# A change to a kernel

A Trainium2 kernel in raw Bass. Each change is traced through the code before it is run; then its result is given, and at the end why.

## The inputs

From the reference program:

~~~python
D_MODEL = 1024
BATCH = 1
SEQ = 256
DEPTH = 2
HEAD_DIM = 64
A_Q_HEADS = 8
A_KV_HEADS = 2
A_BLOCK = 128
WINDOW = 128
ROPE_THETA = 10000.0
B_HEADS = 8
GRID_W = 64
NA_MAX_KH = 8
NA_KW = 16
NA_QBLOCK_W = 16
NA_SPAN_W = 2 * NA_KW
A_Q_DIM = A_Q_HEADS * HEAD_DIM
A_KV_DIM = A_KV_HEADS * HEAD_DIM
B_DIM = B_HEADS * HEAD_DIM
ATTN_IN = A_Q_DIM + 2 * A_KV_DIM + 3 * B_DIM
ATTN_OUT = A_Q_DIM + B_DIM
SSM_D_INNER = 2 * D_MODEL
SSM_HEAD_DIM = 64
SSM_HEADS = SSM_D_INNER // SSM_HEAD_DIM
SSM_GROUPS = 8
SSM_STATE = 128
SSM_CONV = 5
SSM_CHUNK = 128
SSM_CONV_DIM = SSM_D_INNER + 2 * SSM_GROUPS * SSM_STATE
SSM_IN = SSM_D_INNER + SSM_CONV_DIM + 2 * SSM_HEADS
D_FF = 4 * D_MODEL
DN_ALPHA = (2 * DEPTH) ** 0.25
DN_BETA = (8 * DEPTH) ** -0.25
LN_EPS = 1e-5
RMS_EPS = 1e-5
NEG_INF = -1e30
N_ATTN_LAYERS = (DEPTH + 1) // 2
N_SSM_LAYERS = DEPTH // 2
EPS = 1e-6
BLOCK_Q = 128
RET_HEADS = 4
RET_DK = 64
RET_DV = 128
RET_CHUNK = 128
FOX_HEADS = 4
FOX_DH = 128
MLA_HEADS = 4
def setup_inputs(seed=0):
    out = dict(first_inputs(seed))
    for name, value in second_inputs(seed + 1).items():
        if name != "x":
            out[name + "_2"] = value
    return out
def setup_inputs(seed=0):
    import zlib
    import numpy as np
    out = dict(_drawn_inputs(seed))
    spreads = {}
    factors = {'attn_sink': 8.0,
     'attn_rpb': 5.934,
     'ssm_conv_b': 3.34,
     'ssm_D': 3.925,
     'mla_q_norm_g_2': 8.0,
     'mla_kv_norm_g_2': 5.379,
     'gate_b_2': 8.0,
     'router_grp_b_2': 5.941,
     'router_exp_b_2': 8.0}
    for name, (base, spread) in spreads.items():
        noise = np.random.default_rng([zlib.crc32(name.encode()), seed]).standard_normal(out[name].shape)
        drawn = base * np.exp(spread * noise) if base else spread * noise
        out[name] = __import__('jax').numpy.asarray(drawn.astype(out[name].dtype))
    for name, factor in factors.items():
        out[name] = (out[name] * factor).astype(out[name].dtype)
    return out
~~~

## The kernel

This version passes the check below. Parts that the changes do not touch are left out, as marked.

~~~python
from contextlib import ExitStack
import numpy as np
import concourse.bass as bass
from concourse import mybir
F32 = mybir.dt.float32
I32 = mybir.dt.int32
ALU = mybir.AluOpType
ACT = mybir.ActivationFunctionType
AX = mybir.AxisListType.X
P = 128
T = 256
D = 1024
NEG = -1e30
NRING = 4
SLAB = 4096
# ... lines 16 to 26 left out
    def at(self, *key):
        if self.counting:
            return []
        return self.known[key]
class Counted:
    def then_inc(self, sem, n=1):
        return self
# ... lines 34 to 39 left out
class Engine:
# ... lines 41 to 45 left out
    def wait_ge(self, *events):
        need = {}
        for ev in events:
            for sem, value in ev if isinstance(ev, list) else [ev] if ev else []:
                need[sem] = max(need.get(sem, 0), value)
        for sem, value in need.items():
            if self.past.get(sem, 0) < value:
                self.past[sem] = value
                self.e.wait_ge(self.sems[sem], value)
    def then_inc(self, ins, *keys):
        self.n[self.sem] = self.n.get(self.sem, 0) + 1
        ins.then_inc(self.sems[self.sem], 1)
        ev = (self.sem, self.n[self.sem])
        for key in keys:
            self.board.put(key if isinstance(key, tuple) else (key,), ev)
        return ev
# ... lines 62 to 65 left out
        for key in keys:
            self.board.put(key if isinstance(key, tuple) else (key,), ev)
        return ev
    def mm(self, o, lhsT, rhs, start, stop):
        return self.e.matmul(o, lhsT=lhsT, rhs=rhs, start=start, stop=stop, skip_group_check=True)
    def act(self, o, i, func, bias=0.0, scale=1.0, acc=None):
        if acc is None:
            return self.e.activation(o, i, func, bias=bias, scale=scale)
        return self.e.activation(o, i, func, bias=bias, scale=scale, accum_out=acc)
    def ts(self, o, i, s1, s2, op0, op1=None):
        if s2 is None:
            return self.e.tensor_scalar(o, i, s1, None, op0)
        return self.e.tensor_scalar(o, i, s1, s2, op0, op1)
    def stt(self, o, i0, s, i1, op0, op1):
        return self.e.scalar_tensor_tensor(out=o, in0=i0, scalar=s, in1=i1, op0=op0, op1=op1)
    def tt(self, o, a, b, op):
        return self.e.tensor_tensor(o, a, b, op)
    def cp(self, o, i):
        if self.name == "act":
            return self.e.copy(o, i)
        return self.e.tensor_copy(o, i)
    def red(self, o, i, op):
        return self.e.tensor_reduce(o, i, AX, op)
    def recip(self, o, i):
        return self.e.reciprocal(o, i)
class Places:
# ... lines 92 to 98 left out
    def take(self, key, hold=False):
# ... lines 100 to 107 left out
    def drop(self, key):
        self.turn.append(self.home[key])
# ... lines 110 to 113 left out
        self.ap, self.size, self.pos = ap, size, 0
    def get(self, *shape):
        n = 1
        for s in shape:
            n *= s
        a = self.ap[:, self.pos:self.pos + n]
        self.pos += n
        assert self.pos <= self.size, (self.pos, self.size)
        if len(shape) == 2:
            a = a.rearrange("p (a b) -> p a b", a=shape[0])
        if len(shape) == 3:
            a = a.rearrange("p (a b c) -> p a b c", a=shape[0], b=shape[1])
        return a
def build(nc, d, out, consts):
    with ExitStack() as ctx:
        board = Board()
        at = board.at
        def sb(name, shape, dt=F32):
            return ctx.enter_context(nc.sbuf_tensor(name, shape, dt))
        psb = [ctx.enter_context(nc.psum_tensor(f"ps{i}", [P, 512], F32))[:, :] for i in range(8)]
        banks = Places(psb)
        ringt = sb("ring", [P, NRING * SLAB])
        X = sb("X", [P, 2, D])[:, :, :]
        XTGB = sb("XTGB", [P, SLAB])[:, :]
        XT = XTGB[:, 0:2048].rearrange("p (c t) -> p c t", c=8)
        GB = XTGB[:, 2048:SLAB].rearrange("p (a f) -> p a f", a=2)
        small = sb("small", [P, 512])[:, :]
        C = {}
# ... lines 142 to 147 left out
        ASZ = 32072
        TOP = ASZ - 3 * SLAB
        arena = Arena(sb("arena", [P, ASZ])[:, :], ASZ)
        arena.pos = ASZ - sum(consts[name] for name in FIRST)
# ... lines 152 to 164 left out
        for e in ("pe", "act", "dve", "pool"):
            for st in STAGES:
                sems[f"{e}_{st}"] = ctx.enter_context(nc.semaphore(f"s_{e}_{st}"))
# ... lines 168 to 178 left out
        def load(sp, key, src, kc, n, hold=False):
# ... lines 180 to 184 left out
        def slab(sp, key, name, off, kc, n, hold=False):
            load(sp, key, d[name][off:off + P * kc * n].rearrange("(p f) -> p f", p=P), kc, n, hold)
        def slabs_in_halves(sp, keys, name, offs, kc, n, by_chunk, sem):
            place = {}
            for h in range(2):
                for j, (key, off) in enumerate(zip(keys, offs)):
# ... lines 191 to 200 left out
                    else:
                        hs = slice(h * n // 2, (h + 1) * n // 2)
# ... lines 203 to 220 left out
        def bank(pe, *key, hold=False):
            i, was = banks.take(key, hold)
            if was is not None:
                pe.wait_ge(at("read", *was))
            return psb[i]
        def ps_of(*key):
            return banks.of(key)
        def bcast(src):
            return src.partition_broadcast(P)
        def gemm_t1(pe, key, s, n, t, ready=None, kcs=8, xt=XT, mid=None):
# ... lines 231 to 240 left out
        def gemm_t(pe, key, s, n, by_t=None, kcs=8, xt=XT):
            for t in range(2):
                gemm_t1(pe, key, s, n, t, by_t[t] if by_t else None, kcs, xt)
        def gemm_f(pe, key, s, nf, kcs=8, xt=XT, also=None, mid=None):
# ... lines 245 to 266 left out
        def turned(e, key, t, dst, n, done):
# ... lines 268 to 273 left out
        def keep_clock(pe, key, n):
            for i in range(n):
                ps = bank(pe, "idle", key, i)
                pe.then_inc(pe.mm(ps, C["ident"], C["tri"], True, True), ("read", "idle", key, i))
# ... lines 278 to 282 left out
        def rows_turned_act(act, n, t, g, b, *events):
            act.wait_ge(at("xt", n, t, 0), *events)
            for c in range(4):
                ins = act.act(XT[:, c, t * P:(t + 1) * P], ps_of("xt", n, t, 0)[:, c * P:(c + 1) * P], ACT.Identity,
                              scale=g[:, c:c + 1], bias=b[:, c:c + 1])
# ... lines 288 to 337 left out
        def rstd(pool, o, before, *done):
# ... lines 339 to 402 left out
        arena.pos = 0
# ... lines 404 to 439 left out
        def attn_pe(pe):
# ... lines 441 to 520 left out
            def between(what):
                for j in what:
                    if j < 10:
                        proj(j)
                    else:
                        out_a(j - 10)
# ... lines 527 to 543 left out
        def attn_act(act):
# ... lines 545 to 579 left out
            def between(what):
                for j in what:
                    if j < 10:
                        proj(j)
# ... lines 584 to 673 left out
        def ada_dve(v, l, n, acc, ab, between=None):
# ... lines 675 to 696 left out
        def ada_b_pool(pool, l, ab):
            rows = d["ada_b"][12 * l:12 * l + 12, :].rearrange("(r j) n -> j r n", j=4)
# ... lines 699 to 942 left out
        arena.pos = 0
# ... lines 944 to 955 left out
        dmod = [nc.dram_tensor(f"mod{l}", (12, 512), F32).ap() for l in range(2)]
        def keep_mod(pool, l):
            pool.wait_ge(at("modc", l))
            rows = dmod[l].rearrange("(r j) n -> j r n", j=4)
# ... lines 960 to 1000 left out
        arena.pos = 0
# ... lines 1002 to 1014 left out
        arena.pos = s_pos
# ... lines 1016 to 1082 left out
        def ssm_pe(pe):
            pe.stage("ssm")
            def turn_x(g):
                for t in range(2):
                    ps = bank(pe, "sx", t, g)
                    pe.wait_ge(at("xc", 2 * g), at("xc", 2 * g + 1))
                    for j in range(4):
                        ins = pe.e.transpose(ps[:, j * P:(j + 1) * P], xcT[:, 4 * g + j, t * P:(t + 1) * P], C["ident"])
                    pe.then_inc(ins, ("sx", t, g))
# ... lines 1092 to 1248 left out
        def ssm_dve(v):
# ... lines 1250 to 1299 left out
            def least(i):
# ... lines 1301 to 1357 left out
        arena.pos = 0
        C["dmask"] = arena.get(consts["dmask"])
        f_at = arena.pos
        arena.pos = SLAB
# ... lines 1362 to 1366 left out
        GATE = {2: arena.ap[:, ASZ - D:ASZ], 5: arena.get(D)}
# ... lines 1368 to 1370 left out
        arena.pos = xbase + 12 * T
# ... lines 1372 to 1383 left out
        arena.pos = xbase
        hX[1] = [arena.get(4, P) for _ in range(4)]
        arena.pos = TOP + 2 * SLAB
        hS[1] = [arena.get(4, T) for _ in range(3)]
        assert arena.pos <= ASZ - D
        rs2 = small[:, 60:62]
# ... lines 1390 to 1392 left out
        def rms_var(v, n, t):
            v.wait_ge(at("sq", n, t))
            v.then_inc(v.ts(rs2[:, t:t + 1], rs2[:, t:t + 1], 1.0 / D, 1e-6, ALU.mult, ALU.add), ("var", n, t))
        def rms_rows(e, n, t, hh, x, c0=0, c1=8):
# ... lines 1397 to 1484 left out
        arena.pos = xbase
# ... lines 1486 to 1498 left out
        arena.pos = after_misc
# ... lines 1500 to 1516 left out
        arena.pos = after_misc
# ... lines 1518 to 1524 left out
        arena.pos = keep
        m_bufs = att_bufs()
        arena.pos = max(att_end, arena.pos)
# ... lines 1528 to 1540 left out
        arena.pos = work
        mg = arena.get(8, T)
        sq_out = arena.ap[:, arena.pos:arena.pos + D]
        m_t = [arena.get(2, T) for _ in range(2)]
        m_o = [arena.get(512) for _ in range(2)]
# ... lines 1546 to 1627 left out
        def slab_results(v, l, k, r):
            c11, c12, c21, c22 = block_parts(l, k)
            done = block_done(l, k)
# ... lines 1631 to 1726 left out
        def branch_results(v, l, br, between):
            c = branch_parts(XT if br else mg)
            c11, c12, c21, c22 = c
            gate = branch_parts(gT[:, br * 8:br * 8 + 8, :])
# ... lines 1731 to 1784 left out
        def causal_pe(pe, l, br, h, what, v_, bufs):
# ... lines 1786 to 1793 left out
            else:
                ps = bank(pe, "cv", *k, h)
                pe.wait_ge(at("cpt", *k, h), at("v", *k))
                hs = slice(h * P, h * P + P)
# ... lines 1798 to 1847 left out
        def mix_pe(pe, l, nn):
# ... lines 1849 to 1865 left out
            ob = [bank(pe, "ro", l, t, hold=True) for t in range(2)]
            for i in range(2):
# ... lines 1868 to 1876 left out
                for h in (2 * i, 2 * i + 1):
                    gap(h)
                    s_ = r_s[h % 2]
                    hs = slice(h * P, h * P + P)
# ... lines 1881 to 1929 left out
            for t in range(2):
# ... lines 1931 to 1934 left out
                pe.then_inc(ins, ("qp", l, t), *([("free", ("wq", l))] if t else []))
# ... lines 1936 to 1944 left out
            for t in range(2):
# ... lines 1946 to 1948 left out
                pe.then_inc(ins, ("vm", l, t), *([("free", ("wkv", l))] if t else []))
# ... lines 1950 to 1980 left out
            ws = [weights(("ow", l, n)) for n in range(2)]
            ps = bank(pe, "rc", l)
            pe.wait_ge(at("rwg", l))
            pe.then_inc(pe.mm(ps[:, 0:36], C["ones"], rsum, True, True), ("rc", l))
# ... lines 1985 to 2022 stand in the diff
                s, r = divmod(n, 4)
                if r == 0:
                    slab_first(act, l, OF_GATE[s])
                elif s:
                    for j in ((0, 1), (2,), (3,))[r - 1]:
                        gate_out(4 * s - 4 + j)
            def gate_out(q):
                act.wait_ge(at("gsum", l, q // 4), at("hgb", l))
                act.then_inc(act.act(gT[:, q, :], gT[:, q, :], ACT.Tanh, bias=gb[:, q:q + 1], scale=0.5), ("gate", l, q))
            act.wait_ge(at("misc", l, 0))
            act.then_inc(act.cp(misc[:, 0, :], ps_of("misc", l, 0)[:, 0:452]), ("misc ready", l), ("read", "misc", l, 0))
            slab_first(act, l, 0)
            slab_first(act, l, 1)
            for t in range(2):
                turned(act, ("rqT", l), t, rqT, 2, ("rT", l))
# ... lines 2038 to 2052 left out
            for t in range(2):
                act.wait_ge(k)
                k = act.then_inc(act.act(sq_q, misc[:, t, 4:260], ACT.Square, acc=rs_q[:, t:t + 1]), ("mq sq", l))
            k = None
            for t in range(2):
                act.wait_ge(k)
                k = act.then_inc(act.act(sq_k, misc[:, t, 260:388], ACT.Square, acc=rs_k[:, t:t + 1]), ("mkv sq", l))
# ... lines 2060 to 2072 left out
            for h in range(0, 4, 2):
                act.wait_ge(at("qn", l, h))
                act.then_inc(act.act(qnT[:, h:h + 2, :], two(ps_of("qn", l, h)), ACT.Copy, scale=MS), ("mla ready", l),
                             ("read", "qn", l, h))
            act.wait_ge(at("kn", l, 0))
            act.then_inc(act.cp(knT[:, 0:2, :], two(ps_of("kn", l, 0))), ("mla ready", l), ("read", "kn", l, 0))
            act.wait_ge(at("vm", l, 0))
            act.then_inc(act.cp(vM[:, 0, :], ps_of("vm", l, 0)), ("v", 2, l), ("read", "vm", l, 0))
# ... lines 2081 to 2094 left out
                gate_out(q)
            for br in BR_BLOCKS:
                branch_first(act, l, br)
            x_turned(act, l, 0, 0)
            act.wait_ge(at("rows", nn + 1, 0))
# ... lines 2100 to 2109 stand in the diff
                gain_dve(v, 1)
            def gates(q):
                slab_results(v, l, OF_GATE[q // 4], q % 4)
                for k, part in SUMS.get(q, ()):
                    slab_sums(v, l, k, part)
            v.wait_ge(at("gate_b", l), at("XT", nn, 1))
            v.then_inc(v.ts(gb, gb, 0.5, None, ALU.mult), ("hgb", l))
            k = None
            v.wait_ge(at("rope2"))
            for t in range(2):
                if t:
                    x_sums(v, l, nn)
                    for part in range(3):
                        slab_sums(v, l, 0, part)
# ... lines 2124 to 2128 left out
            v.then_inc(v.cp(misc[:, 1, :], ps_of("misc", l, 1)[:, 0:452]), ("misc ready", l), ("read", "misc", l, 1))
# ... lines 2130 to 2159 left out
            v.then_inc(v.ts(rs8, mv8[:, :, 1], 1.0, 1e-6, ALU.mult, ALU.add), ("rvar", l))
# ... lines 2161 to 2238 left out
            v.then_inc(v.cp(knT[:, 2:4, :], two(ps_of("kn", l, 2))), ("mla ready", l), ("read", "kn", l, 2))
            v.wait_ge(at("vm", l, 1))
            v.then_inc(v.cp(vM[:, 1, :], ps_of("vm", l, 1)), ("v", 2, l), ("read", "vm", l, 1))
# ... lines 2242 to 2274 left out
            k = v.then_inc(v.stt(g, g, 1.0, rgain[:, l, :], ALU.add, ALU.mult))
            v.wait_ge(k)
            v.then_inc(v.tt(rwg, rw, g.unsqueeze(2).to_broadcast([P, 8, 36]), ALU.mult), ("rwg", l))
            k = v.then_inc(v.tt(rws, rw, rcol[l][:, 0, :].unsqueeze(2).to_broadcast([P, 8, 36]), ALU.mult))
            v.wait_ge(k)
            v.then_inc(v.red(rsum, rws.rearrange("p c e -> p e c"), ALU.add), ("rwg", l))
            for fp in range(4):
                m_, t_ = mg[:, 2 * fp:2 * fp + 2, :], m_t[fp % 2]
                g_ = gT[:, 16 + 2 * fp:18 + 2 * fp, :]
                v.wait_ge(at("br", l, 2, fp), at("gate", l, 16 + 2 * fp), at("gate", l, 17 + 2 * fp))
                k = v.then_inc(v.stt(t_, g_, 1.0, two(ps_of("br", l, 2, fp)), ALU.add, ALU.mult), ("read", "br", l, 2, fp))
                v.wait_ge(k, at("mg 1", l, fp // 2 * 2), at("mg 1", l, fp // 2 * 2 + 1))
                v.then_inc(v.tt(m_, m_, t_, ALU.add), ("mg", l, fp), ("free", ("extra", l)))
            v.wait_ge(at("MOD", l, 2))
            v.wait_ge(at("rc", l), at("router_b"))
            v.then_inc(v.tt(rbias[:, l, :], rbias[:, l, :], ps_of("rc", l)[:, 0:36], ALU.add), ("rbias", l), ("read", "rc", l))
# ... lines 2291 to 2316 stand in the diff
            if l:
                gate_rows(pool, 1, 2, at("free", last_over_gate[0]))
                gate_rows(pool, 1, 5, at("xy ready", 0, NP - 1, 1))
                pool.wait_ge(at("free", last_over_mask[0]))
                pool.landed(pool.e.dma_start(C["dmask"], d["const_dmask"]), "dmask", ("dmask", 1))
# ... lines 2322 to 2326 left out
            rstd(pool, rs8, at("rvar", l), ("rrstd", l))
            pool.wait_ge(at("yT", l, 0))
            pool.landed(pool.e.dma_start(fbb, bcast(d["fox_fb"][l:l + 1, :])), "fox_fb", ("fox_fb", l))
            rstd(pool, rs_q, at("mq var", l), ("mq rstd", l))
            rstd(pool, rs_k, at("mkv var", l), ("mkv rstd", l))
            rms_pool(pool, nn + 1)
        arena.pos = xbase + 2 * SLAB
        cw = arena.get(2, 2, 32)
        code, wc = cw[:, :, 0, :], cw[:, :, 1, :]
        mgm = arena.get(2, 36)
        msk, gm = mgm[:, :, 0:32], mgm[:, :, 32:36]
        gcode = arena.get(2, 4)
        lg = arena.get(2, 36)
        m1, sel = arena.get(2, 8), arena.get(2, 8)
        pg, pgs = arena.get(2, P), arena.get(2, P)
        pgt = arena.get(T)
        cs = arena.get(2, 8)
        psel = arena.get(P)
        pw = arena.get(P)
        pwt2 = arena.get(2 * P)
        pwt = [pwt2[:, k * P:(k + 1) * P] for k in range(2)]
        xr = arena.get(D)
        xg = arena.get(8, P)
        xr_q = xr.rearrange("p (c q) -> p c q", c=8)
        x_s = x_h = arena.get(512)
        x_y = arena.get(D)
        x_ht_at = arena.pos
        x_ht = arena.get(4, P)
        assert arena.pos <= TOP
# ... lines 2356 to 2361 stand in the diff
        ptok = {NP - 2: pg.rearrange("p t s -> p (t s)"), NP - 1: pwt2}
        def general_views():
            w1, w3, w2 = slots[0:3]
            return (w1.rearrange("p (c n) -> p c n", c=8), w3.rearrange("p (c n) -> p c n", c=8),
                    w2.rearrange("p (c n) -> p c n", c=4))
# ... lines 2367 to 2381 left out
        def general_pe(pe, l):
            w1v, w3v, w2v = general_views()
            pe.wait_ge(at("gen rows", l))
# ... lines 2385 to 2505 left out
        def moe_pool(pool, l, nn):
            pool.stage(f"moe{l}")
            pool.wait_ge(at("rows", nn - 1, 0), at("rows", nn - 1, 1))
            pool.landed(pool.e.dma_start(dkeep[l], X), "keep", ("keep", l))
            if l == 0:
                pool.landed(pool.e.dma_start(gb, d["gate_b"][P:2 * P, :]), "gate_b", ("gate_b", 1))
            else:
                pool.wait_ge(at("free", last_over_gate[l]))
                pool.landed(pool.e.dma_start(GATE[2], bcast(d["final_g"][0:1, :])), "gb", ("gb", "final"))
            general(pool, l, flag_reg(pool, l), general_pool)
# ... lines 2516 to 2533 stand in the diff
                ps = bank(pe, name, l, g)
                pe.wait_ge(at("pg", l, g), at("code", l) if name == "gc" else at("wc", l))
                if name == "gcw":
                    pe.wait_ge(at("code", l))
                k = {"gc": slice(0, 1), "gw": slice(1, 2), "gcw": slice(0, 2)}[name]
                for t in range(2):
                    ins = pe.mm(ps[:, 0:16].rearrange("p (k e) -> p k e", k=2)[:, k, :], pg[:, t, :],
                                cw[:, t, k, 8 * g:8 * g + 8], t == 0, t == 1)
                pe.then_inc(ins, (name, l, g))
            def turn_g(g):
                ps = bank(pe, "pgt", l, g)
                for t in range(2):
                    ins = pe.e.transpose(ps[:, t * P:(t + 1) * P], pg[:, t, :], C["ident"])
                pe.then_inc(ins, ("pgt", l, g))
            def gather(i, c0):
                pe.wait_ge(at("psel", l, i), at("xr ready", l, i // 4, 0), at("xr ready", l, i // 4, 1))
# ... lines 2550 to 2552 left out
                pe.then_inc(ins, ("xg", l, i, c0))
            def turn_w(i):
                ps = bank(pe, "pw", l, i)
                pe.wait_ge(at("pw", l, i))
                if i not in ptok:
                    ins = pe.e.transpose(ps[:, 0:P], pw, C["ident"])
                else:
                    pe.wait_ge(at("pgt ready", l, NG - 1))
                    ins = pe.mm(ps[:, 0:T], pw, pgt, True, True)
                pe.then_inc(ins, ("pwt", l, i))
            def inner(i, nm):
# ... lines 2564 to 2566 left out
                for c in range(8):
                    pe.wait_ge(at("xg ready", l, i, c // 4 * 4 if i else c // 2 * 2))
                    if c == 4 and i == NP - 1 and nm == "exp_w3":
                        pe.wait_ge(at("w half", (nm, l, i, 0)), at("w half", (nm, l, i, 1)))
# ... lines 2571 to 2573 left out
                    if c == 3 and i == 0:
                        pe.then_inc(ins, ("free half", (nm, l, i, 0)), ("free half", (nm, l, i, 1)))
                pe.then_inc(ins, (nm, l, i), ("free", (nm, l, i, 0)), ("free", (nm, l, i, 1)))
# ... lines 2577 to 2582 left out
            def outer(i):
# ... lines 2584 to 2586 left out
                def part(f, n):
# ... lines 2588 to 2591 left out
                if i < NP - 1:
# ... lines 2593 to 2595 left out
                    pe.then_inc(ins, ("xy", l, i, 0), ("xy", l, i, 1), ("free", ("exp_w2", l, i, 0)),
                                ("free", ("exp_w2", l, i, 1)))
                else:
                    for n in range(2):
                        if n:
                            pe.wait_ge(at("w half", ("exp_w2", l, i, 0)), at("w half", ("exp_w2", l, i, 1)))
# ... lines 2602 to 2605 left out
                        pe.then_inc(ins, ("xy", l, i, n), *([("free", ("exp_w2", l, i, j)) for j in range(2)] if n else []))
# ... lines 2607 to 2614 left out
            def scatter(g):
                for n in range(2):
                    pe.wait_ge(at("pgt ready", l, g), at("yg", l, g, n))
                    for t in range(2):
                        ps = bank(pe, "xo", l, g, t, n)
                        pe.then_inc(pe.mm(ps, pgt[:, t * P:(t + 1) * P], x_y[:, n * 512:(n + 1) * 512], True, True),
                                    ("xo", l, g, t, n))
            def to_tokens(i, n, ts_):
                g = NG + i - (NP - 2)
                pe.wait_ge(at("pwt ready", l, i), at("xy ready", l, i, n))
                for t in ts_:
# ... lines 2626 to 2637 stand in the diff
            for i in range(NP):
                inner(i, "exp_w1")
                if i == 0:
                    group_cols(0, "gw")
                    for t in range(2):
                        ins = pe.mm(rank[:, 64:100], C["ones"], mgm[:, t, :], t == 0, t == 1)
                    pe.then_inc(ins, ("counts", l))
                    banks.drop(("rank", l))
# ... lines 2646 to 2649 left out
                elif i % 4 == 3 and i + 1 < NP:
                    for n in range(2):
                        group_rows(i // 4 + 1, n)
# ... lines 2653 to 2689 left out
        def moe_act(act, l, nn):
            act.stage(f"moe{l}")
            def turned_x(i):
                for c0 in (0, 4) if i else (0, 2, 4, 6):
                    act.wait_ge(at("xg", l, i, c0))
# ... lines 2695 to 2699 left out
                    act.then_inc(ins, ("xg ready", l, i, c0), ("read", "xg", l, i, c0))
            def group_rows(g):
                for n in range(2):
                    act.wait_ge(at("xr", l, g, n))
                    if g:
                        act.wait_ge(at("xg", l, 4 * g - 1, 4))
                    act.then_inc(act.cp(xr_q[:, :, n * 64:(n + 1) * 64],
                                        ps_of("xr", l, g, n).rearrange("p (q c) -> p c q", c=8)), ("xr ready", l, g, n),
                                 ("read", "xr", l, g, n))
# ... lines 2709 to 2712 left out
            for i in range(NP):
# ... lines 2714 to 2723 left out
                act.then_inc(act.cp(x_ht, ps_of("xht", l, i).rearrange("p (a b) -> p a b", a=4)),
# ... lines 2725 to 2730 left out
            if l == 0:
                square_act(act, nn, 0, hrows, X, *av_done(l, 0))
                rms_rows(act, nn, 0, hrows, X, 4, 8)
                square_act(act, nn, 1, hrows, X, *av_done(l, 1))
                for t in range(2):
                    rms_turned_act(act, 1, nn, t)
        def moe_dve(v, l, nn):
# ... lines 2738 to 2775 stand in the diff
                v.wait_ge(at(name, l, g))
                k = {"gc": slice(0, 1), "gw": slice(1, 2), "gcw": slice(0, 2)}[name]
                v.then_inc(v.cp(cs[:, k, :], ps_of(name, l, g)[:, 0:16].rearrange("p (k e) -> p k e", k=2)[:, k, :]),
                           *([("gc in", l, g)] if name != "gw" else []), *([("gw in", l, g)] if name != "gc" else []),
                           ("read", name, l, g))
            def group_turned(g):
                v.wait_ge(at("pgt", l, g))
# ... lines 2783 to 2801 stand in the diff
                if i >= 1:
                    v.wait_ge(at("xg", l, i - 1, 4 if i > 1 else 6), at("pw", l, i - 1))
                v.then_inc(v.tt(psel.rearrange("p (e s) -> p e s", e=2),
                                C["iota"][:, 0:CAP].unsqueeze(1).to_broadcast([P, 2, CAP]),
                                cs[:, 0, j:j + 2].unsqueeze(2).to_broadcast([P, 2, CAP]), ALU.is_equal), ("psel", l, i))
            def weigh(i):
                j = 2 * (i % 4)
                v.wait_ge(at("psel", l, i), at("gw in", l, i // 4))
                if i >= 1:
                    v.wait_ge(at("pwt", l, i - 1))
                v.then_inc(v.tt(pw.rearrange("p (e s) -> p e s", e=2), psel.rearrange("p (e s) -> p e s", e=2),
                                cs[:, 1, j:j + 2].unsqueeze(2).to_broadcast([P, 2, CAP]), ALU.mult), ("pw", l, i))
            def weights_turned(i):
                v.wait_ge(at("pwt", l, i))
                if i in ptok:
                    if i == NP - 1:
                        v.wait_ge(at("xc", l, i - 2, 1))
                    v.then_inc(v.cp(ptok[i], ps_of("pw", l, i)[:, 0:T]), ("pwt ready", l, i), ("read", "pw", l, i))
                    return
                if i >= 2:
                    v.wait_ge(at("xc", l, i - 2, 1))
# ... lines 2823 to 2829 stand in the diff
            v.then_inc(v.tt(ex[:, :, 4:12], sel, bc2(s4[:, :, 1:2], 8), ALU.subtract), ("ex", l))
            v.wait_ge(at("exp ex", l))
            v.then_inc(v.red(s4[:, :, 3:4], ex[:, :, 0:4], ALU.add))
            k = v.then_inc(v.red(s4[:, :, 4:5], ex[:, :, 4:12], ALU.add))
            v.wait_ge(k)
# ... lines 2835 to 2838 left out
            k = v.then_inc(v.tt(pr_, pr_, m1, ALU.mult))
            v.wait_ge(k)
            k = v.then_inc(v.red(s4[:, :, 7:8], pr_, ALU.add))
# ... lines 2842 to 2848 left out
            v.then_inc(v.tt(four(wc), per_group(gm), per_expert(pr_), ALU.mult), ("wc", l))
            def group_sum(g, n):
                v.wait_ge(at("xc", l, LAST[g], n), at("MOD", l, 5))
                v.then_inc(v.tt(x_y[:, n * 512:(n + 1) * 512], ys[n], GATE[5][:, n * 512:(n + 1) * 512], ALU.mult),
# ... lines 2853 to 2860 left out
            def rows_out(i, n):
                hs = slice(n * 512, (n + 1) * 512)
# ... lines 2863 to 2878 left out
            v.then_inc(v.red(small[:, 170:171], ps[:, 64:96], ALU.max), ("read", "rank", l))
            k = v.then_inc(v.red(small[:, 172:173], ps[:, 96:100], ALU.max), ("read", "rank", l))
            v.wait_ge(k)
            k = v.then_inc(v.stt(small[:, 170:171], small[:, 172:173], CAP / P, small[:, 170:171], ALU.mult, ALU.max))
# ... lines 2883 to 2936 left out
        def end_dve(v):
            v.stage("end")
            for t in range(2):
                rms_var(v, 9, t)
                v.wait_ge(at("rstd", 9, t), at("gb", "final"))
                for n in range(2):
                    hs = slice(n * 512, (n + 1) * 512)
                    v.then_inc(v.stt(X[:, t, hs], X[:, t, hs], rs2[:, t:t + 1], GATE[2][:, hs], ALU.mult, ALU.mult),
                               ("out", t, n))
        def end_sp(sp):
            for t in range(2):
                for n in range(2):
                    hs = slice(n * 512, (n + 1) * 512)
# ... lines 2950 to 3033 left out
def constants():
# ... lines 3035 to 3056 left out
    for h in range(4):
        lg = np.log1p(-np.exp2(-5.0 - h))
# ... lines 3059 to 3061 left out
        m1 = np.where(q1 >= i, np.exp(lg * np.maximum(q1 - i, 0)), 0.0)
# ... lines 3063 to 3157 left out
~~~

## The check

Each version is built for the chip and then run in the instruction-level simulator with its race detector on. The run must end, and the outputs must be finite and agree with the reference within bounds. A version can fail by a data race, a semaphore race, a deadlock, NaN or inf, wrong values, a read of memory that it has not written, or a refusal by the build. The simulator fills memory that was never written with NaN and refuses most reads of bytes that still belong to an earlier tile.

## Change 1, to the kernel above

~~~diff
--- before.py
+++ after.py
@@ -1985,38 +1985,69 @@
             def turn_x(t, n):
                 turn(pe, ("xr", l, n), t, lambda c: X[:, t, n * 512 + c * P:n * 512 + (c + 1) * P], 4,
                      at("rows half", nn + 1, t, n))
-            def router(t, n):
-                ps = ps_of("rt", l, t) if n else bank(pe, "rt", l, t, hold=True)
-                pe.wait_ge(at("xrT", l, t, n))
-                for c in range(4 * n, 4 * n + 4):
+            def router(t, c0, c1):
+                ps = ps_of("rt", l, t) if c0 else bank(pe, "rt", l, t, hold=True)
+                for c in range(c0, c1):
+                    pe.wait_ge(at("xrT", l, t, c))
                     ins = pe.mm(ps[:, 0:36], XT[:, c, t * P:(t + 1) * P], rwg[:, c, :], c == 0, c == 7)
-                if n:
+                if c1 == 8:
                     pe.then_inc(ins, ("rt", l, t), *([("free", ("router", l))] if t else []))
                     banks.drop(("rt", l, t))
-            def out(t, n, **between):
-                ps = bank(pe, "ob", l, t, n)
+            def turn_pair(c0):
+                ps = bank(pe, "xr pair", l, c0)
+                pe.wait_ge(at("rows part", nn + 1, c0))
+                for c in range(c0, c0 + 2):
+                    ins = pe.e.transpose(ps[:, (c - c0) * P:(c - c0 + 1) * P], X[:, 1, c * P:(c + 1) * P], C["ident"])
+                pe.then_inc(ins, ("xr pair", l, c0))
+            def out(t, n, h=None, **between):
+                ps = bank(pe, "ob", l, t, n) if h is None else bank(pe, "ob quarter", l, h)
+                a, b = (0, 512) if h is None else (256 * h, 256 * h + 256)
                 pe.wait_ge(at("w", ("ow", l, n)))
                 for c in range(8):
                     if f"before_{c}" in between:
                         between[f"before_{c}"]()
                     pe.wait_ge(at("mg", l, c // 2))
-                    ins = pe.mm(ps, mg[:, c, t * P:(t + 1) * P], ws[n][:, c, :], c == 0, c == 7)
-                pe.then_inc(ins, ("ob", l, t, n), *([("free", ("ow", l, n))] if t else []))
+                    ins = pe.mm(ps[:, 0:b - a], mg[:, c, t * P:(t + 1) * P], ws[n][:, c, a:b], c == 0, c == 7)
+                if h is None:
+                    pe.then_inc(ins, ("ob", l, t, n), *([("free", ("ow", l, n))] if t else []))
+                else:
+                    pe.then_inc(ins, ("ob quarter", l, h), ("free", ("ow", l, n)))
+            def group_rank():
+                ps = bank(pe, "grank", l, hold=True)
+                pe.wait_ge(at("gm", l, 0))
+                pe.mm(ps[:, 0:4], C["lt"], gm[:, 0, :], True, True)
+                pe.then_inc(pe.mm(ps[:, 4:8], C["ones"], gm[:, 0, :], True, False), ("grank", l, 0))
+            def expert_rank():
+                ps = bank(pe, "rank", l, hold=True)
+                pe.wait_ge(at("msk", l, 0))
+                pe.mm(ps[:, 0:32], C["lt"], msk[:, 0, :], True, True)
+                pe.then_inc(pe.mm(ps[:, 32:64], C["ones"], msk[:, 0, :], True, False), ("rank", l, 0))
+            def first_rows(n):
+                ps = bank(pe, "xr", l, 0, n, hold=True)
+                pe.wait_ge(at("pgs", l, 0, 0))
+                pe.mm(ps, pgs[:, 0, :], X[:, 0, n * 512:(n + 1) * 512], True, False)
             out(0, 0)
             out(0, 1, before_4=lambda: turn_x(0, 0))
-            out(1, 0, before_3=lambda: turn_x(0, 1), before_6=lambda: router(0, 0))
-            out(1, 1, before_2=lambda: router(0, 1), before_4=lambda: turn_x(1, 0))
-            router(1, 0)
-            keep_clock(pe, ("rows", l), 1)
-            turn_x(1, 1)
-            keep_clock(pe, ("turned", l), 1)
-            router(1, 1)
+            out(1, 0, before_3=lambda: turn_x(0, 1), before_6=lambda: router(0, 0, 4))
+            out(1, 1, 0, before_2=lambda: router(0, 4, 8), before_6=lambda: turn_x(1, 0))
+            out(1, 1, 1, before_4=group_rank, before_7=lambda: router(1, 0, 4))
+            turn_pair(4)
+            expert_rank()
+            first_rows(0)
+            router(1, 4, 6)
+            turn_pair(6)
+            first_rows(1)
+            router(1, 6, 8)
             keep_clock(pe, ("logits", l), 1)
         def x_turned(e, l, t, n):
             e.wait_ge(at("xr", l, n, t, 0))
             ins = e.cp(XT[:, 4 * n:4 * n + 4, t * P:(t + 1) * P],
                        ps_of("xr", l, n, t, 0).rearrange("p (a b) -> p a b", a=4))
-            e.then_inc(ins, ("xrT", l, t, n), ("read", "xr", l, n, t, 0))
+            e.then_inc(ins, *[("xrT", l, t, c) for c in range(4 * n, 4 * n + 4)], ("read", "xr", l, n, t, 0))
+        def pair_turned(e, l, c0):
+            e.wait_ge(at("xr pair", l, c0))
+            ins = e.cp(XT[:, c0:c0 + 2, P:T], ps_of("xr pair", l, c0)[:, 0:256].rearrange("p (a b) -> p a b", a=2))
+            e.then_inc(ins, ("xrT", l, 1, c0), ("xrT", l, 1, c0 + 1), ("read", "xr pair", l, c0))
         def mix_act(act, l, nn):
             act.stage(f"mix{l}")
             def gap(n):
@@ -2100,10 +2131,12 @@
             k = act.then_inc(act.act(sq_out, X[:, 0, :], ACT.Square, acc=rs2[:, 0:1]), ("sq", nn + 1, 0))
             x_turned(act, l, 0, 1)
             x_turned(act, l, 1, 0)
-            for n in range(2):
-                act.wait_ge(at("rows half", nn + 1, 1, n), k)
-                act.then_inc(act.act(sq_out[:, n * 512:(n + 1) * 512], X[:, 1, n * 512:(n + 1) * 512], ACT.Square, scale=1.0 / 32,
-                                     acc=small[:, 171:172] if n else rs2[:, 1:2]), ("sq", nn + 1, 1))
+            for c0, c1, total in ((0, 4, rs2[:, 1:2]), (4, 6, small[:, 171:172]), (6, 8, small[:, 174:175])):
+                if c0 == 4:
+                    pair_turned(act, l, 4)
+                act.wait_ge(at("rows part", nn + 1, c0), k)
+                act.then_inc(act.act(sq_out[:, c0 * P:c1 * P], X[:, 1, c0 * P:c1 * P], ACT.Square, scale=1.0 / 32, acc=total),
+                             ("sq part", nn + 1, c0))
         def mix_dve(v, l, nn):
             v.stage(f"mix{l}")
             if l == 0:
@@ -2291,26 +2324,35 @@
             def logits(t):
                 v.wait_ge(at("rt", l, t), at("rbias", l), at("rstd", nn + 1, t))
                 v.then_inc(v.stt(lg[:, t, :], ps_of("rt", l, t)[:, 0:36], rs2[:, t:t + 1], rbias[:, l, :], ALU.mult,
-                                 ALU.add), ("lg", l), ("read", "rt", l, t))
-            for t in range(2):
-                for n in range(2):
-                    o = m_o[n]
-                    hs = slice(n * 512, (n + 1) * 512)
-                    v.wait_ge(at("ob", l, t, n))
-                    k = v.then_inc(v.stt(o, ps_of("ob", l, t, n), 0.5, GATE[2][:, n * 512:(n + 1) * 512], ALU.mult,
-                                         ALU.mult),
-                                   ("read", "ob", l, t, n), *([("free", ("gate row", l))] if t and n else []))
-                    v.wait_ge(k)
-                    v.then_inc(v.tt(X[:, t, hs], X[:, t, hs], o, ALU.add), ("rows", nn + 1, t),
-                               ("rows half", nn + 1, t, n))
-                if t:
-                    x_turned(v, l, 1, 1)
-                    logits(0)
-                if t == 0:
-                    rms_var(v, nn + 1, 0)
-                else:
-                    v.wait_ge(at("sq", nn + 1, 1))
-                    v.then_inc(v.ts(rs2[:, 1:2], rs2[:, 1:2], small[:, 171:172], 1e-6, ALU.add, ALU.add), ("var", nn + 1, 1))
+                                 ALU.add), ("lg", l, t), ("read", "rt", l, t))
+            def add_out(t, c0, c1, key):
+                hs = slice(c0 * P, c1 * P)
+                o = m_o[c0 // 4][:, c0 % 4 * P:c0 % 4 * P + (c1 - c0) * P]
+                v.wait_ge(at(*key))
+                k = v.then_inc(v.stt(o, ps_of(*key)[:, 0:(c1 - c0) * P], 0.5, GATE[2][:, hs], ALU.mult, ALU.mult),
+                               ("read", *key), *([("free", ("gate row", l))] if t and c1 == 8 else []))
+                v.wait_ge(k)
+                v.then_inc(v.tt(X[:, t, hs], X[:, t, hs], o, ALU.add), ("rows", nn + 1, t),
+                           ("rows part", nn + 1, c0) if t else ("rows half", nn + 1, t, c0 // 4),
+                           *([("rows half", nn + 1, t, 0)] if t and c0 == 0 else []))
+            for n in range(2):
+                add_out(0, 4 * n, 4 * n + 4, ("ob", l, 0, n))
+            rms_var(v, nn + 1, 0)
+            add_out(1, 0, 4, ("ob", l, 1, 0))
+            logits(0)
+            best_group(v, l, 0)
+            beaten_experts(v, l, 0)
+            add_out(1, 4, 6, ("ob quarter", l, 0))
+            first_places(v, l, nn + 1, 0)
+            best_experts(v, l, 0)
+            first_selector(v, l, 0)
+            add_out(1, 6, 8, ("ob quarter", l, 1))
+            expert_places(v, l, 0)
+            v.wait_ge(at("sq part", nn + 1, 0), at("sq part", nn + 1, 4))
+            k = v.then_inc(v.ts(rs2[:, 1:2], rs2[:, 1:2], small[:, 171:172], 1e-6, ALU.add, ALU.add))
+            pair_turned(v, l, 6)
+            v.wait_ge(k, at("sq part", nn + 1, 6))
+            v.then_inc(v.ts(rs2[:, 1:2], rs2[:, 1:2], small[:, 174:175], None, ALU.add), ("var", nn + 1, 1))
             logits(1)
         def mix_pool(pool, l, nn):
             pool.stage(f"mix{l}")
@@ -2356,6 +2398,48 @@
         arena.pos = x_ht_at
         ex, tm = arena.get(2, 12), arena.get(2, 32)
         pr_, s4 = arena.get(2, 8), arena.get(2, 16)
+        beat4, beat8 = arena.get(16), arena.get(256)
+        worse = arena.get(32)
+        assert arena.pos <= TOP
+        def best_group(v, l, t):
+            x, w = lg[:, t, 0:4], beat4.rearrange("p (a b) -> p a b", a=4)
+            least = C["beats"].rearrange("p (a b) -> p a b", a=8)[:, 0:4, 0:4]
+            v.wait_ge(at("lg", l, t))
+            k = v.then_inc(v.tt(w, x.unsqueeze(1).to_broadcast([P, 4, 4]), x.unsqueeze(2).to_broadcast([P, 4, 4]), ALU.subtract))
+            v.wait_ge(k)
+            k = v.then_inc(v.tt(w, w, least, ALU.is_gt))
+            v.wait_ge(k)
+            k = v.then_inc(v.red(gm[:, t, :], w, ALU.add))
+            v.wait_ge(k)
+            v.then_inc(v.ts(gm[:, t, :], gm[:, t, :], 0.5, None, ALU.is_lt), ("gm", l, t), ("gm", l))
+        def beaten_experts(v, l, t):
+            x = lg[:, t, 4:36].rearrange("p (g e) -> p g e", g=4)
+            w = beat8.rearrange("p (g a b) -> p g a b", g=4, a=8)
+            least = C["beats"].rearrange("p (a b) -> p a b", a=8)
+            k = v.then_inc(v.tt(w, x.unsqueeze(2).to_broadcast([P, 4, 8, 8]), x.unsqueeze(3).to_broadcast([P, 4, 8, 8]),
+                                ALU.subtract))
+            v.wait_ge(k)
+            v.then_inc(v.tt(w, w, least.unsqueeze(1).to_broadcast([P, 4, 8, 8]), ALU.is_gt), ("beat8", l, t))
+        def first_places(v, l, n, t):
+            v.wait_ge(at("grank", l, t), at("gm", l, t), at("rstd", n, t))
+            k = v.then_inc(v.stt(gcode[:, t, :], ps_of("grank", l)[:, 4 * t:4 * t + 4], 1.0, gm[:, t, :], ALU.add, ALU.mult),
+                           ("gcode", l), ("read", "grank", l))
+            v.wait_ge(k)
+            v.then_inc(v.ts(pgs[:, t, :], C["iota"], gcode[:, t, 0:1], rs2[:, t:t + 1], ALU.is_equal, ALU.mult),
+                       ("pgs", l, 0, t))
+        def best_experts(v, l, t):
+            four = lambda x: x.rearrange("p (g e) -> p g e", g=4)
+            v.wait_ge(at("beat8", l, t))
+            k = v.then_inc(v.red(four(worse), beat8.rearrange("p (g a b) -> p g a b", g=4, a=8), ALU.add))
+            v.wait_ge(k)
+            v.then_inc(v.stt(four(msk[:, t, :]), four(worse), 1.5, gm[:, t, :].unsqueeze(2).to_broadcast([P, 4, 8]), ALU.is_lt,
+                             ALU.mult), ("msk", l, t), ("msk", l))
+        def first_selector(v, l, t):
+            v.then_inc(v.ts(pg[:, t, :], C["iota"], gcode[:, t, 0:1], None, ALU.is_equal), ("pg", l, 0))
+        def expert_places(v, l, t):
+            v.wait_ge(at("rank", l, t), at("msk", l, t))
+            v.then_inc(v.stt(code[:, t, :], ps_of("rank", l)[:, 32 * t:32 * t + 32], 1.0, msk[:, t, :], ALU.add, ALU.mult),
+                       ("code", l))
         LAST = (3, 7, 11, 13)
         HALVED = [[(nm, l, 0, j) for nm in ("exp_w1", "exp_w3") for j in range(2)] for l in range(2)]
         last_over_gate, last_over_mask = {}, {}
@@ -2516,18 +2600,21 @@
             rms_pool(pool, nn)
         def moe_pe(pe, l, nn):
             pe.stage(f"moe{l}")
-            ps = bank(pe, "grank", l)
-            pe.wait_ge(at("gm", l))
-            pe.mm(ps[:, 0:8].rearrange("p (t g) -> p t g", t=2), C["lt"], gm, True, False)
-            pe.then_inc(pe.mm(ps[:, 4:8], C["ones"], gm[:, 0, :], False, True), ("grank", l))
-            def group_rows(g, n, between=None):
+            ps = ps_of("grank", l)
+            pe.wait_ge(at("gm", l, 1))
+            pe.then_inc(pe.mm(ps[:, 4:8], C["lt"], gm[:, 1, :], False, True), ("grank", l, 1))
+            banks.drop(("grank", l))
+            def last_rows(n):
+                pe.wait_ge(at("pgs", l, 0, 1))
+                pe.then_inc(pe.mm(ps_of("xr", l, 0, n), pgs[:, 1, :], X[:, 1, n * 512:(n + 1) * 512], False, True),
+                            ("xr", l, 0, n))
+                banks.drop(("xr", l, 0, n))
+            def group_rows(g, n):
                 pe.wait_ge(at("pgs", l, g), at("rows", nn - 1, 0), at("rows", nn - 1, 1))
                 if g >= 2:
                     pe.wait_ge(*[at("sum", l, g - 2, t, n) for t in range(2)])
                 ps = bank(pe, "xr", l, g, n)
                 for t in range(2):
-                    if t and between:
-                        between()
                     ins = pe.mm(ps, pgs[:, t, :], X[:, t, n * 512:(n + 1) * 512], t == 0, t == 1)
                 pe.then_inc(ins, ("xr", l, g, n))
             def group_cols(g, name):
@@ -2626,12 +2713,12 @@
                     ps = bank(pe, "xo", l, g, t, n)
                     pe.then_inc(pe.mm(ps, ptok[i][:, t * P:(t + 1) * P], x_y[:, n * 512:(n + 1) * 512], True, True),
                                 ("xo", l, g, t, n))
-            group_rows(0, 0)
-            rank = bank(pe, "rank", l, hold=True)
-            pe.wait_ge(at("msk", l))
-            pe.mm(rank[:, 0:64].rearrange("p (t e) -> p t e", t=2), C["lt"], msk, True, False)
-            pe.then_inc(pe.mm(rank[:, 32:64], C["ones"], msk[:, 0, :], False, True), ("rank", l))
-            group_rows(0, 1, lambda: group_cols(0, "gc"))
+            last_rows(0)
+            rank = ps_of("rank", l)
+            pe.wait_ge(at("msk", l, 1))
+            pe.then_inc(pe.mm(rank[:, 32:64], C["lt"], msk[:, 1, :], False, True), ("rank", l, 1))
+            last_rows(1)
+            group_cols(0, "gc")
             for c0 in (0, 2, 4, 6):
                 gather(0, c0)
             ys = [bank(pe, "ys", l, n, hold=True) for n in range(2)]
@@ -2738,38 +2825,20 @@
             v.stage(f"moe{l}")
             def bc2(x, n):
                 return x.to_broadcast([P, 2, n])
-            def best(x, n, many, mask, k, *done):
-                w = pw[:, 0:2 * n * n].rearrange("p (t a b) -> p t a b", t=2, a=n)
-                v.wait_ge(k)
-                k = v.then_inc(v.tt(w, x.unsqueeze(2).to_broadcast([P, 2, n, n]), x.unsqueeze(3).to_broadcast([P, 2, n, n]),
-                                    ALU.subtract))
-                v.wait_ge(k)
-                least = C["beats"].rearrange("p (a b) -> p a b", a=8)[:, 0:n, 0:n]
-                k = v.then_inc(v.tt(w, w, least.unsqueeze(1).to_broadcast([P, 2, n, n]), ALU.is_gt))
-                v.wait_ge(k)
-                k = v.then_inc(v.red(mask, w, ALU.add))
-                v.wait_ge(k)
-                return v.then_inc(v.ts(mask, mask, many - 0.5, None, ALU.is_lt), *done)
             def four(x):
                 return x.rearrange("p t (g e) -> p t g e", g=4)
             def per_group(x):
                 return x.unsqueeze(3).to_broadcast([P, 2, 4, 8])
             def per_expert(x):
                 return x.unsqueeze(2).to_broadcast([P, 2, 4, 8])
-            def groups():
-                v.wait_ge(at("grank", l), at("gm", l))
-                v.then_inc(v.stt(gcode, ps_of("grank", l)[:, 0:8].rearrange("p (t g) -> p t g", t=2), 1.0, gm, ALU.add,
-                                 ALU.mult), ("gcode", l), ("read", "grank", l))
             def group_places(g):
                 v.wait_ge(at("gcode", l), at("rstd", nn - 1, 0), at("rstd", nn - 1, 1))
-                if g:
-                    v.wait_ge(at("xr", l, g - 1, 1))
+                v.wait_ge(at("xr", l, g - 1, 1))
                 for t in range(2):
                     v.then_inc(v.ts(pgs[:, t, :], C["iota"], gcode[:, t, g:g + 1], rs2[:, t:t + 1], ALU.is_equal, ALU.mult),
                                ("pgs", l, g))
-                if g:
-                    v.wait_ge(at("pgt", l, g - 1),
-                              *([at("gcw", l, g - 1)] if g > 1 else [at("gc", l, 0), at("gw", l, 0)]))
+                v.wait_ge(at("pgt", l, g - 1),
+                          *([at("gcw", l, g - 1)] if g > 1 else [at("gc", l, 0), at("gw", l, 0)]))
                 v.then_inc(v.tt(pg, C["iota"].unsqueeze(1).to_broadcast([P, 2, P]),
                                 gcode[:, :, g:g + 1].to_broadcast([P, 2, P]), ALU.is_equal), ("pg", l, g))
             def group_cols(g, name):
@@ -2783,19 +2852,13 @@
                 if g:
                     v.wait_ge(at("xo", l, g - 1, 1, 1))
                 v.then_inc(v.cp(pgt, ps_of("pgt", l, g)[:, 0:T]), ("pgt ready", l, g), ("read", "pgt", l, g))
-            k = best(lg[:, :, 0:4], 4, 1, gm, at("lg", l), ("gm", l))
-            v.wait_ge(k)
-            k = v.then_inc(v.tt(four(tm), four(lg[:, :, 4:36]), per_group(gm), ALU.mult))
-            v.wait_ge(k)
-            k = v.then_inc(v.red(sel, tm.rearrange("p t (g e) -> p t e g", g=4), ALU.add))
-            groups()
-            group_places(0)
-            k = best(sel, 8, 2, m1, k)
-            v.wait_ge(k)
-            v.then_inc(v.tt(four(msk), per_group(gm), per_expert(m1), ALU.mult), ("msk", l))
+            best_group(v, l, 1)
+            beaten_experts(v, l, 1)
+            first_places(v, l, nn - 1, 1)
+            best_experts(v, l, 1)
+            first_selector(v, l, 1)
+            expert_places(v, l, 1)
             ps = ps_of("rank", l)
-            v.wait_ge(at("rank", l))
-            v.then_inc(v.stt(code, ps[:, 0:64].rearrange("p (t e) -> p t e", t=2), 1.0, msk, ALU.add, ALU.mult), ("code", l))
             def places(i):
                 j = 2 * (i % 4)
                 v.wait_ge(at("gc in", l, i // 4))
@@ -2823,7 +2886,12 @@
                 v.then_inc(v.cp(pwt[i % 2], ps_of("pw", l, i)[:, 0:P]), ("pwt ready", l, i), ("read", "pw", l, i))
             group_cols(0, "gc")
             places(0)
+            k = v.then_inc(v.tt(four(tm), four(lg[:, :, 4:36]), per_group(gm), ALU.mult))
+            v.then_inc(v.red(m1, msk.rearrange("p t (g e) -> p t e g", g=4), ALU.add))
+            v.wait_ge(k)
+            k = v.then_inc(v.red(sel, tm.rearrange("p t (g e) -> p t e g", g=4), ALU.add))
             v.then_inc(v.red(s4[:, :, 0:1], lg[:, :, 0:4], ALU.max))
+            v.wait_ge(k)
             k = v.then_inc(v.red(s4[:, :, 1:2], sel, ALU.max))
             v.wait_ge(k)
             v.then_inc(v.tt(ex[:, :, 0:4], lg[:, :, 0:4], bc2(s4[:, :, 0:1], 4), ALU.subtract), ("ex", l))
~~~

### Trace

1. Hunks in order.
- H1, `mix_pe`: `router` takes chunk ranges. New `turn_pair`, quarter banks "ob quarter", and `group_rank`, `expert_rank`, `first_rows`, which hold banks "grank", "rank", "xr" 0/1. "xrT" is keyed per chunk; `pair_turned` is new.
- H2, `mix_act`: the squares of X[:,1] go in three parts into `rs2[:,1:2]`, `small[:,171:172]`, `small[:,174:175]`.
- H3, `mix_dve`: `add_out`, "lg" keyed per t, routing for t=0 moved into the mix stage.
- H4: new arena buffers `beat4`, `beat8`, `worse` and six routing helpers.
- H5, `moe_pe`: second halves of "grank" and "xr".
- H6: second half of "rank"; "gc" moved after `last_rows(1)`.
- H7, `moe_dve`: `best` and `groups` removed; `group_places` is for g≥1 only.
- H8: t=1 routing through the helpers.
- H9: `tm`, `m1`, `sel` computed later.

2. PSUM bits in "grank". The first matmul writes columns 0:4 with start=True. The second, `ps[:, 4:8], C["ones"], gm[:, 0, :], True, False`, also has start=True. The Trainium skill, PSUM — Partial Sum Buffer, states that this clears the bank's bits but not its data. Columns 0:4 keep their values and are never accumulated again. Columns 4:8 have their bits set, the bank is held, and the `lt` matmul on `gm[:,1]` with start=False adds. The sum is ones·gm0 + lt·gm1, as before. "rank" has the same shape with 0:32 and 32:64. The "counts" matmul into 64:100 starts a fresh group, clearing bits only.

3. Bank collision on "grank". The vector engine reads columns 0:4 in `first_places(…,0)`, and PE writes 4:8 later in `moe_pe` after `at("gm", l, 1)`. That event comes from `best_group(v,l,1)`, later on the same vector queue, which is a strict FIFO. The read ends first. The first read waits `at("grank", l, 0)`, attached to the last matmul. For "rank", `expert_places(…,0)` waits "rank" 0 and precedes the "msk" 1 event; the collision is excluded.

4. Deadlock. The chains are run by hand.
- `group_rank` needs "gm" 0, which needs "rt" 0 (from `router(0,4,8)`, earlier on PE) and "rstd" 0 from the pool.
- `turn_pair(4)` needs "rows part" 4, from `add_out(1,4,6)`, which needs "ob quarter" 0, issued earlier.
- `expert_rank` needs "msk" 0, preceded by `first_places`, which needs "grank" 0, issued inside quarter 1.
- `turn_pair(6)` needs `add_out(1,6,8)`, which needs quarter 1.
- The vector engine then waits "rank" 0, "sq part" 0 and 4 and "xr pair" 6, all issued without needing later vector work.
- On ACT, `pair_turned(act,l,4)` needs only `turn_pair(4)`.
- Held banks reach five: grank, rt 1, rank, xr 0, xr 1. Three rotate, holding quarter 1, pair 4 and pair 6, whose readers do not wait on later PE work. The body of `take` is left out. No cycle appears.

5. Squares. The parts cover chunks 0:4, 4:6, 6:8, each waiting on its "rows part" and on `k` for the earlier write to `sq_out`. The vector engine adds part 0 + part 4 + 1e-6, then waits `k` and "sq part" 6 before adding `small[:,174:175]`. The printed uses of `small` are 60:62, 170:173 and 174, so they do not overlap. In `add_out`, c0=4 gives `m_o[1][:,0:256]` and c0=6 gives `m_o[1][:,256:512]`, which are disjoint.

6. Same-engine reads. The Trainium skill, VectorE: DVE Perf Modes, warns that a read after a write on that engine is not safe without a semaphore. New reads are tested.
- `best_group`: waits "lg" t, then `k` at each step.
- `beaten_experts` reads `lg[:,t]`, already waited in `best_group`.
- `best_experts` waits "beat8"; `gm` was waited in `first_places` through `at("gm", l, t)`.
- `first_selector` reads `gcode`, waited by `k` in `first_places`.
- `expert_places` waits "msk" t.
- H9: `m1` reads `msk`, waited. `sel` waits the `tm` write. `red(s4[…1:2], sel)` now has `v.wait_ge(k)`. `m1` is read by `pr_ * m1` after later counts on the same semaphore have been waited.
- Reuse of `beat4`, `beat8`, `worse` at t=1 follows `at("lg", l, 1)`, a count above all t=0 routing work. The increments sit on a "mix" semaphore, and that wait covers them.

7. Values. `worse` counts, within each group of 8, the experts that beat each one; `< 1.5` keeps two; the product with `gm` keeps the chosen group. The old path ranked `sel`, which is the chosen group's logits plus zeros, so the mask is equal. `m1` summed over groups returns the two-hot vector. `C["iota"]` is used at width P in `group_places` with the same `ts` form. The `stt` operands are SBUF with three dimensions; the four-dimension broadcasts match the removed `best`.

8. Arena aliasing. Do the routing buffers, now written during the mix stage, overlap live mix data? They start at `xbase + 2*SLAB`. Offsets in elements: `cw` 0, `mgm` 128, `gcode` 200, `lg` 208, `pg` 312, `pgs` 568 to 824. `x_ht_at` is 128+72+8+72+32+512+256+16+128+128+256+1024+1024+512+1024 = 5192. `ex`, `tm`, `pr_`, `s4` take 136, the new buffers 304, total 440, under the 512 of `x_ht`. Space therefore does not grow past the first assert. The positions of `mg`, `sq_out`, `m_o` depend on `work`, which is left out. `logits(0)` in the old code ran after PE finished all `out` calls; it now runs while quarters still read `mg`. The overlap cannot be settled from the printed lines.

9. `x_ht` aliasing. `beat8` and `worse` share bytes with `x_ht`, which ACT writes in the expert loop. That write depends on PE work behind "psel", later on the vector queue than the last use of `worse`. For layer 1, the earlier ACT write and PE reads of `x_ht` precede the whole mix stage. The same ordering covers `pg` (aliased by `ptok`) and `pgs`.

10. Removed waits. Old `group_rows(0,n)` waited both "rows" events. `first_rows` waits "pgs" 0,0, a later vector count than both t=0 adds; `last_rows` waits "pgs" 0,1, later than all t=1 adds. `group_places(1)` waits "xr" (0,1), put by `last_rows(1)`; matmuls complete in order, so it covers `first_rows`. The key ("pgs", l, g) for g≥1 is still put by `group_places`. "pg" 0 and "code" are put twice; the body of `put` is left out, and the old "lg", "rows" and "pgs" keys were put twice with the later event needed. The calls to `group_places` for g≥1 are left out. The pool's `keep` DMA only reads X.

11. XT writes. `pair_turned` writes chunks 4:6 on ACT and 6:8 on the vector engine, columns P:T, from separate banks. `router` waits each chunk's "xrT". The bytes are those the old `x_turned(v,l,1,1)` wrote, and both writes follow PE work that came after `branch` reads of XT.

12. Weighing. No printed line shows a fault. The riskiest new access is the PE accumulation into held "grank" columns 4:8 after the vector read of 0:4, closed by `pe.wait_ge(at("gm", l, 1))`. The open point is the overlap of step 8, which would be a data race. The forecast is a pass.

Verdict before the run: it passes the check (chance of passing: 66 in 100).

### Result

The version passed the check. It also gave the right result on a Trainium2 chip.

## Why change 1 passed

A near version failed with a data race:

~~~text
PsumBankConflict: PSUM bank conflict (core 0): DVE READ(ps3) and the earlier PE WRITE(ps3) both use PSUM bank 3, partitions 0-31, and nothing orders them: the earlier instruction is PE instruction #2824 and engine DVE is only synchronized with PE instructions through #2823.
Prior Instruction I-4269 :  PE Matmult out=[dt.float32@ps3_set+4:[[512, 128], [1, 4]]] in=[dt.float32@arena_set+14136:[[32072, 128], [1, 4]], dt.float32@c_tri_set+128:[[512, 128], [1, 128]]] start_tensor_calc=True stop_tensor_calc=False tile_size=(128, 128) tile_position=(0, 0) 
[cut]
~~~

From that version to this one:

~~~diff
--- before.py
+++ after.py
@@ -2016,11 +2016,11 @@
                 ps = bank(pe, "grank", l, hold=True)
                 pe.wait_ge(at("gm", l, 0))
-                pe.then_inc(pe.mm(ps[:, 0:4], C["lt"], gm[:, 0, :], True, True), ("grank", l, 0))
-                pe.mm(ps[:, 4:8], C["ones"], gm[:, 0, :], True, False)
+                pe.mm(ps[:, 0:4], C["lt"], gm[:, 0, :], True, True)
+                pe.then_inc(pe.mm(ps[:, 4:8], C["ones"], gm[:, 0, :], True, False), ("grank", l, 0))
             def expert_rank():
                 ps = bank(pe, "rank", l, hold=True)
                 pe.wait_ge(at("msk", l, 0))
-                pe.then_inc(pe.mm(ps[:, 0:32], C["lt"], msk[:, 0, :], True, True), ("rank", l, 0))
-                pe.mm(ps[:, 32:64], C["ones"], msk[:, 0, :], True, False)
+                pe.mm(ps[:, 0:32], C["lt"], msk[:, 0, :], True, True)
+                pe.then_inc(pe.mm(ps[:, 32:64], C["ones"], msk[:, 0, :], True, False), ("rank", l, 0))
             def first_rows(n):
                 ps = bank(pe, "xr", l, 0, n, hold=True)
~~~

The riskiest place is the vector engine's early read of the held banks "grank" and "rank", where each helper issues two matmuls into one bank. `first_places` reads only columns 0:4 of "grank" at t=0, while the `C["ones"]` matmul writes columns 4:8. The Trainium skill, PSUM — Partial Sum Buffer, states the rule: a TensorE write and a VectorE read in the same bank and quadrant collide even on disjoint columns. It also states that matmuls complete in program order. The line that holds is `pe.then_inc(pe.mm(ps[:, 4:8], C["ones"], gm[:, 0, :], True, False), ("grank", l, 0))`. With the increment on the second matmul, `at("grank", l, t)` covers both writes.

The near version put the increment on the `C["lt"]` matmul. Its message names I-4269, a write at `ps3_set+4` of 4 columns with `start_tensor_calc=True stop_tensor_calc=False`. That is the `ps[:, 4:8]` matmul of `group_rank`. DVE was synchronized through #2823 and the write was #2824, one instruction later. The reading instruction is cut from the message; it is likely the `stt` in `first_places`. By that skill page such an overlap on the chip raises an error and can corrupt the read; no run of the near version on a chip is shown. `expert_rank` had the same fault on columns 32:64, which the message does not show.

The trace in hindsight. Step 3 decided it: the first read waits `at("grank", l, 0)`, "attached to the last matmul", and "rank" is guarded alike. Step 12 ranked the later accumulation into 4:8 as riskiest; the near version broke at the first read.

Step 6 holds: "lg" and the t=0 routing work are mix-stage events, and the wait on `at("lg", l, t)` in `best_group(v, l, 1)` covers the reuse. Step 7 is too wide in "The `stt` operands are SBUF with three dimensions": that is true of `best_experts` only, while the `stt` in `first_places` and in `expert_places` each read a two-dimension slice of PSUM.

Steps 4 (`take`), 8 (`work`) and 10 (`put`, the `group_places` calls) rested on left-out lines. The pass, by the race detector and by the comparison of values, shows no fault from the overlap of step 8 or the double puts on the paths that ran.

To carry over. When two matmuls write one PSUM bank and another engine reads part of it early, check that the event the reader waits on is attached to the last of those matmuls or to a later one, or that the later matmul waits until after the read, as the one into columns 4:8 in `moe_pe` does. Disjoint columns in the same bank and quadrant give no protection.
